# A change to a kernel

A Trainium2 kernel in raw Bass. Each change is traced through the code before it is run; then its result is given, and at the end why.

## The inputs

From the reference program:

~~~python
D_MODEL = 1024
BATCH = 1
SEQ = 512
DEPTH = 2
N_MIXERS = 2
N_CONV = (DEPTH + 1) // 2
N_ATTN = DEPTH // 2
CONV_WIDTH = 31
N_HEADS = 16
HEAD_DIM = D_MODEL // N_HEADS
BLOCK_Q = 128
PEER_HEADS = 8
PEER_DQ = 256
PEER_DQH = PEER_DQ // 2
N_KEYS = 128
N_EXPERTS = N_KEYS * N_KEYS
PEER_TOPK = 16
PEER_CHUNK = 128
ADA_CHUNKS = 6
EPS = 1e-6
kernel_name = 'hybrid_conv_stickbreak_peer_adaln'
_drawn_inputs = setup_inputs
def setup_inputs(seed: int = 0) -> dict:
    key = jax.random.key(seed)
    ks = jax.random.split(key, 24)
    D = D_MODEL
    n = jax.random.normal
    f = jnp.float32
    inv = D ** -0.5
    return {
        'x': n(ks[0], (BATCH, SEQ, D), f),
        'c': n(ks[1], (BATCH, D), f),
        'ada_w': n(ks[2], (DEPTH, D, ADA_CHUNKS * D), f) * (0.5 * inv),
        'ada_b': n(ks[3], (DEPTH, ADA_CHUNKS * D), f) * 0.01,
        'norm_mix_g': 1.0 + 0.02 * n(ks[4], (DEPTH, D), f),
        'norm_ffn_g': 1.0 + 0.02 * n(ks[5], (DEPTH, D), f),
        'cv_w_in': n(ks[6], (N_CONV, D, 2 * D), f) * inv,
        'cv_b_in': n(ks[7], (N_CONV, 2 * D), f) * 0.01,
        'cv_w_dw': n(ks[8], (N_CONV, CONV_WIDTH, D), f) * CONV_WIDTH ** -0.5,
        'cv_b_dw': n(ks[9], (N_CONV, D), f) * 0.01,
        'cv_ln_g': 1.0 + 0.02 * n(ks[10], (N_CONV, D), f),
        'cv_ln_b': n(ks[11], (N_CONV, D), f) * 0.01,
        'cv_w_out': n(ks[12], (N_CONV, D, D), f) * inv,
        'cv_b_out': n(ks[13], (N_CONV, D), f) * 0.01,
        'sb_w_qkv': n(ks[14], (N_ATTN, D, 3 * N_HEADS * HEAD_DIM), f) * inv,
        'sb_w_o': n(ks[15], (N_ATTN, N_HEADS * HEAD_DIM, D), f) * (N_HEADS * HEAD_DIM) ** -0.5,
        'pk_w_q': n(ks[16], (DEPTH, D, PEER_HEADS * PEER_DQ), f) * inv,
        'pk_keys': n(ks[17], (DEPTH, PEER_HEADS, 2, N_KEYS, PEER_DQH), f) * PEER_DQH ** -0.5,
        'pk_u': n(ks[18], (DEPTH, N_EXPERTS, D), f) * inv,
        'pk_v': n(ks[19], (DEPTH, N_EXPERTS, D), f),
        'final_g': 1.0 + 0.02 * n(ks[20], (D,), f),
    }
def setup_inputs(seed=0):
    import zlib
    import numpy as np
    out = dict(_drawn_inputs(seed))
    spreads = {}
    factors = {'norm_mix_g': 2.736,
     'cv_b_in': 4.221,
     'cv_b_dw': 3.205,
     'cv_ln_g': 2.922,
     'cv_ln_b': 4.126,
     'cv_b_out': 3.014,
     'final_g': 2.939}
    for name, (base, spread) in spreads.items():
        noise = np.random.default_rng([zlib.crc32(name.encode()), seed]).standard_normal(out[name].shape)
        drawn = base * np.exp(spread * noise) if base else spread * noise
        out[name] = __import__('jax').numpy.asarray(drawn.astype(out[name].dtype))
    for name, factor in factors.items():
        out[name] = (out[name] * factor).astype(out[name].dtype)
    return out
~~~

## The kernel

This version passes the check below. Parts that the changes do not touch are left out, as marked.

~~~python
from contextlib import ExitStack, contextmanager
import concourse.bass as bass
from concourse import mybir
F32 = mybir.dt.float32
I32 = mybir.dt.int32
U32 = mybir.dt.uint32
U16 = mybir.dt.uint16
BF16 = mybir.dt.bfloat16
ALU = mybir.AluOpType
ACT = mybir.ActivationFunctionType
AX = mybir.AxisListType
P = 128
D = 1024
SEQ = 512
DEPTH = 2
KB = D // P
TILES = SEQ // P
HALF = 2 * P
WIDTH = 31
HEADS = 16
HD = D // HEADS
PAIRS = HEADS // 2
PH = 8
NK = 128
TOPK = 16
PICKS = PH * TOPK
# ... lines 27 to 31 left out
NC = 256
CHUNK = KB * NC
UR = 8
VR = 4
BATCH = 8
BATCHES = PICKS // BATCH
ROUNDS = 2
ROUND = NK // ROUNDS
GROUP = 8
GROUPS = HALF // GROUP
SPARE = 2
QUAD = 4
PER_BATCH = NK // (2 * BATCHES)
# ... lines 45 to 52 left out
STRIP = 32
STRIPS = P // STRIP
# ... lines 55 to 60 left out
CHAIN = ([("glu", 0, h, i) for h in range(2) for i in range(8)] +
# ... lines 62 to 75 left out
OF_ADA = {_a: _n for _n, _a in enumerate(ADA)}
SH1, SC1, G1, SH2, SC2, G2 = range(0, ADA_CHUNKS, D // NC)
class Steps:
    def __init__(self, engine, sem, met):
        self.engine, self.sem, self.met, self.count, self.static = engine, sem, met, 0, 0
    def apart(self):
        self.engine.sem_inc(self.met, 1)
    def __call__(self, instruction):
        instruction.then_inc(self.sem, 1)
        self.count = self.count + 1
        self.static += 1
        self.engine.wait_ge(self.sem, self.count)
    def behind(self, instruction):
        instruction.then_inc(self.sem, 1)
        self.engine.wait_ge(self.sem, self.count)
        self.count = self.count + 1
        self.static += 1
    def free(self, instruction):
        instruction.then_inc(self.sem, 1)
        self.count = self.count + 1
        self.static += 1
# ... lines 97 to 106 stand in the diff
assert GROUP * ROUND <= 512 and BATCHES % 2 == 0 and SPARE * QUAD == GROUP and QUAD * ROUND == HALF
def build(nc, a, out):
    with ExitStack() as ctx:
        def sb(name, shape, dt=F32):
            return ctx.enter_context(nc.sbuf_tensor(name, shape, dt))
        def ps(name):
            return ctx.enter_context(nc.psum_tensor(name, [P, 512], F32))
        def sem(name):
            return ctx.enter_context(nc.semaphore(name))
        x = sb("x", [P, TILES, D])
        mod_rows = sb("mod_rows", [P, 3 * D])
        g1_row = mod_rows[:, 0:D]
        g2_row = sb("g2_row", [P, D])
        u_rows = sb("u_rows", [P, UR, D])
        v_rows = sb("v_rows", [P, VR, D])
        weights = sb("weights", [P, 2, CHUNK])
        h_rows = sb("h_rows", [P, 2, D])
        h_t = sb("h_t", [P, KB, HALF])
        scratch = sb("scratch", [P, 3 * D])
        region = sb("region", [P, (SPARE + ROUND) * HALF])
# ... lines 127 to 132 left out
        ident = sb("ident", [P, P])
# ... lines 134 to 142 left out
        iota_keys = sb("iota_keys", [P, NK])
# ... lines 144 to 146 left out
        idx_now = sb("idx_now", [P, 2, 2, BATCH], I32)
# ... lines 148 to 158 left out
        gate_max = sb("gate_max", [P, 2, 2, PH])
        gate_sum = sb("gate_sum", [P, 2, 2, PH])
        gate_inv = sb("gate_inv", [P, 2, 2, PH])
        xn = scratch[:, 0:D]
        qs = scratch[:, D:2 * D].rearrange("p (s n) -> p s n", s=2)
        y_tmps = scratch[:, 2 * D:3 * D].rearrange("p (c n) -> p c n", c=2)
        y_tmp = scratch[:, 2 * D + 512:3 * D]
        hot2 = scratch[:, 0:2 * GROUP * NK].rearrange("p (s t n) -> p s t n", s=2, t=GROUP)
        hot1 = scratch[:, 2 * GROUP * NK:2 * GROUP * (NK + ROUND)].rearrange("p (s t n) -> p s t n", s=2, t=GROUP)
# ... lines 168 to 173 stand in the diff
               [u_rows[:, i:i + 2, :].rearrange("p r n -> p (r n)") for i in range(0, UR, 2)] + ada_slots)
        sub_keys = u_rows[:, 0:2, :].rearrange("p r n -> p (r n)")
        scores = [u_rows[:, 2:6, :].rearrange("p r n -> p (r n)").rearrange("p (t n) -> p t n", t=2),
                  v_rows[:, 0:4, :].rearrange("p r n -> p (r n)").rearrange("p (t n) -> p t n", t=2)]
        h_w = u_rows[:, 6:8, :].rearrange("p r n -> p (r n)").rearrange("p (k t) -> p k t", k=KB)
        columns_of = [h_t, h_w]
        keys_t = region[:, 0:4096].rearrange("p (k t) -> p k t", k=KB)
        values = region[:, 4096:8192].rearrange("p (t n) -> p t n", t=TILES)
        q_t = region[:, 8192:10240].rearrange("p (k t) -> p k t", k=KB)
        room = [[region[:, 10240 + i * 2048:10240 + (i + 1) * 2048] for i in range(3)],
                [r.rearrange("p r n -> p (r n)") for r in (u_rows[:, 2:4, :], v_rows[:, 0:2, :], u_rows[:, 4:6, :])]]
        beta_of, stay_of = ([r[i].rearrange("p (e t n) -> p e t n", e=2, t=2) for r in room] for i in (0, 2))
        a_t_of = [r[1].rearrange("p (e j q) -> p e j q", e=2, q=HALF) for r in room]
        PAST = WIDTH - 1
        LONG = PAST + SEQ
        u_t = region[:, 0:KB * LONG].rearrange("p (k t) -> p k t", k=KB)
        c_ts = [region[:, 4336 + i * 2048:6384 + i * 2048].rearrange("p (k t) -> p k t", k=KB) for i in range(2)]
        ln_rstd = region[:, 8432:8688]
        b_out_row = region[0:1, 8704:9728]
        c_sq = region[:, 12800:14848].rearrange("p (k t) -> p k t", k=KB)
        final_row = region[:, 0:1024]
        rank_room = [region[:, 10240:12288], u_rows[:, 2:4, :].rearrange("p r n -> p (r n)")]
        chosen_of = [r[:, 1024:1536].bitcast(BF16).rearrange("p (k n) -> p k n", k=TOPK) for r in rank_room]
        gates_0 = region[:, SPARE * HALF:].rearrange("p (i t) -> p i t", t=HALF)
        gates_1 = region[:, 0:ROUND * HALF].rearrange("p (q i r) -> p q i r", i=ROUND, r=QUAD)
        out_e = [ps(f"out_e{i}") for i in range(4)]
        acc = [ps("acc0"), ps("acc1")]
        mid = [ps("mid0"), ps("mid1")]
        turned = [acc[0], acc[1], mid[1]]
        UNITS = 2 * HEADS
        AFTER = FIRST
        PROJECTED = ((0, 1), (2,), (3, 4), (5,), (6, 7), (8,), (), ())
        def keys_seen(tt):
# ... lines 207 to 212 stand in the diff
            return cols[:, at:at + size] if i is None else cols[:, i + at:i + at + n]
        cols_in, b_out_in, final_in, keys_in = map(sem, ("cols_in", "b_out_in", "final_in", "keys_in"))
        x_in = [sem(f"x_in{h}") for h in range(2)]
        consts_ready = sem("consts_ready")
        weights_in = [sem(f"weights_in{i}") for i in range(2)]
        bias_in = sem("bias_in")
        now_in = [sem(f"now_in{i}") for i in range(NOW)]
        now_used = sem("now_used")
        ada_in = [sem(f"ada_in{i}") for i in range(2)]
        late_in = [sem(f"late_in{i}") for i in range(2)]
        late_used = sem("late_used")
        spare_in = [sem(f"spare_in{i}") for i in range(SPARES)]
        acc_full, acc_free, ada_used = sem("acc_full"), sem("acc_free"), sem("ada_used")
        c_silu_ready, c_pad_ready, strips_ready, ada_full, ada_ready, cols_full, rows_full, mod_ready, rows_ready, back_full = map(
            sem, ("c_silu_ready", "c_pad_ready", "strips_ready", "ada_full", "ada_ready", "cols_full", "rows_full", "mod_ready",
                  "rows_ready", "back_full"))
        root_ready, rstd_ready, xn_ready, xn_t_full, h_t_ready, h_rows_ready = map(
            sem, ("root_ready", "rstd_ready", "xn_ready", "xn_t_full", "h_t_ready", "h_rows_ready"))
        conv_ready, mean_full, centred, squared, var_full, dev_ready, normed, silu_ready = map(
            sem, ("conv_ready", "mean_full", "centred", "squared", "var_full", "dev_ready", "normed", "silu_ready"))
        scores_full, scores_ready = map(sem, ("scores_full", "scores_ready"))
# ... lines 234 to 239 stand in the diff
        u_in = [sem(f"u_in{i}") for i in range(UR)]
        v_in = [sem(f"v_in{i}") for i in range(VR)]
        u_used, v_used = sem("u_used"), sem("v_used")
        dots_ready, gelu_ready, acts_ready, x_dense, x_gather = map(
            sem, ("dots_ready", "gelu_ready", "acts_ready", "x_dense", "x_gather"))
        utab_in = [sem(f"utab_in{i}") for i in range(2)]
        vtab_in = [sem(f"vtab_in{i}") for i in range(2)]
        picks_t_full, picks_t_ready, hots_ready, hots_marked, hots_weighed, gates_full, gates_ready = map(
            sem, ("picks_t_full", "picks_t_ready", "hots_ready", "hots_marked", "hots_weighed", "gates_full", "gates_ready"))
        e_dots_full, e_gelu_ready, e_act_ready, vtab_used = map(
            sem, ("e_dots_full", "e_gelu_ready", "e_act_ready", "vtab_used"))
        act_steps, dve_steps, pool_steps = sem("act_steps"), sem("dve_steps"), sem("pool_steps")
        pool_waits_met, dve_waits_met = sem("pool_waits_met"), sem("dve_waits_met")
        last_root_ready, out_ready, stored = sem("last_root_ready"), sem("out_ready"), sem("stored")
        LAST = (2, 3, 0, 1)
        CREDIT = 2
        U_CREDIT, V_CREDIT = BATCH, BATCH
        def full(stage, l, h, i):
            return NUMBER[stage, l, h, i] + 1
        def free(stage, l, h, i):
            return CREDIT + NUMBER[stage, l, h, i] + 1
        def half_no(l, h):
            return 2 * l + h
        def norm_no(l, h, which, tt):
            return ((l * 2 + which) * 2 + (1 - h if l and not which else h)) * 2 + tt
        def normed_rows(h, which, tt):
            return h_rows[:, tt, :] if which and h else xn
        N_NORMS = 4 * 2 * DEPTH
# ... lines 268 to 273 stand in the diff
        def _(sp):
            sp.dma_start(cols[:, :], a["cols"]).then_inc(cols_in, 16)
            src = {("ada", 0): a["ada0"], ("ada", 1): a["ada1"], ("glu", 0): a["w_in"], ("out", 0): a["w_out"],
                   ("pk", 0): a["pk0"], ("qkv", 1): a["w_qkv"], ("out", 1): a["w_o"], ("pk", 1): a["pk1"]}
            def load(n):
                stage, l, h, i = CHAIN[n]
                if (stage, l, h) == ("qkv", 1, 1) and i in AHEAD:
                    sp.wait_ge(vtab_used, l * NK - 1 + n % 2)
                elif n >= 2:
# ... lines 283 to 285 left out
                sp.dma_start(weights[:, n % 2, :], src[stage, l][i, :, :]).then_inc(weights_in[n % 2], 16)
            def load_ada(l, i):
                n = OF_ADA[l, i]
                sp.wait_ge(*((ada_used, n - 1) if n >= 2 else (now_used, NOW)))
                sp.dma_start(ada_slots[n % 2], src["ada", l][i, :, :]).then_inc(ada_in[n % 2], 16)
# ... lines 291 to 297 left out
            def tables(l):
# ... lines 299 to 301 left out
                def v_in_(i, s):
                    sp.dma_start(weights[:, s, D:2 * D], a["pk_v"][bass.ds((i + l * NK) * NK, NK), :]).then_inc(vtab_in[s], 16)
# ... lines 304 to 332 left out
            for n in range(len(CHAIN)):
# ... lines 334 to 336 left out
                at = CHAIN[n]
# ... lines 338 to 345 left out
                if at[:3] == ("pk", 0, 1) and at[3] < SPARES:
                    sp.dma_start(spare_slots[at[3]], a["ada1"][ADA_CHUNKS - LATE - SPARES + at[3], :, :]).then_inc(spare_in[at[3]], 16)
# ... lines 348 to 354 left out
            sp.wait_ge(e_act_ready, DEPTH * NK)
# ... lines 356 to 361 left out
        def _(pool):
            steps = Steps(pool, pool_steps, pool_waits_met)
            steps(nc.gpsimd.memset(ident[:, :], 0.0))
            steps(nc.gpsimd.affine_select(out=ident[:, :], in_=ident[:, :], compare_op=ALU.not_equal, fill=1.0,
                                          base=0, pattern=[[-1, P]], channel_multiplier=1))
            steps(nc.gpsimd.memset(keep_past[:, :], 1.0))
            steps(nc.gpsimd.affine_select(out=keep_past[:, :], in_=keep_past[:, :], compare_op=ALU.is_gt, fill=0.0,
                                          base=0, pattern=[[-1, P]], channel_multiplier=1))
            steps(nc.gpsimd.memset(not_past[:, :], 0.0))
            steps(nc.gpsimd.affine_select(out=not_past[:, :], in_=not_past[:, :], compare_op=ALU.is_gt, fill=1.0,
                                          base=0, pattern=[[-1, P]], channel_multiplier=1))
            steps(nc.gpsimd.memset(ones_mean[:, :], 1.0 / D))
            steps(nc.gpsimd.iota(iota_keys[:, :], pattern=[[1, NK]], base=0, channel_multiplier=0,
# ... lines 375 to 378 left out
            def stage_indices(q, b, par, dst):
                steps(nc.gpsimd.tensor_copy(idx_now[:, dst, par, :], pick_idx[:, q % 2, bass.ds(b * BATCH, BATCH)]))
            def u_row(q, b, par, r):
                pool.wait_ge(u_used, (b + q * BATCHES) * BATCH + (r + 1 + U_CREDIT - UR))
                steps.apart()
                nc.gpsimd.indirect_dma_start(u_rows[:, r, :], None, a["pk_u"], bass.IndirectOffsetOnAxis(
                    ap=idx_now[:, 0, par, r:r + 1], axis=0)).then_inc(u_in[r], 16)
            def v_row(q, b, par, r):
                pool.wait_ge(v_used, (b + q * BATCHES) * BATCH + (r + 1 + V_CREDIT - VR))
                steps.apart()
                nc.gpsimd.indirect_dma_start(v_rows[:, r % VR, :], None, a["pk_v"], bass.IndirectOffsetOnAxis(
                    ap=idx_now[:, 1, par, r:r + 1], axis=0)).then_inc(v_in[r % VR], 16)
            def indices(q, b, par, dst):
                pool.wait_ge(*((u_used, (b + q * BATCHES) * BATCH + (1 + U_CREDIT - BATCH)) if dst == 0 else
# ... lines 393 to 399 stand in the diff
                for r in range(BATCH):
# ... lines 401 to 406 stand in the diff
                nc.gpsimd.iota(iota_places, pattern=[[1, TOPK], [0, 4 * TOPK]], base=0, channel_multiplier=0,
                               allow_small_or_imprecise_dtypes=True).then_inc(iota_ready, 1)
            def look_up(l, h, head):
                number = PK[l, h] + head
                tt_op, ts_op, copy = nc.gpsimd.tensor_tensor, nc.gpsimd.tensor_scalar, nc.gpsimd.tensor_copy
                chosen = chosen_of[h]
                here = slice(head * TOPK, (head + 1) * TOPK)
                pool.wait_ge(found, number + 1)
                steps(copy(top_f[:, :, :, :], top_i[:, number % 3]))
                for tc in range(4):
                    lists = chosen[:, :, tc * TOPK:(tc + 1) * TOPK]
                    steps.free(tt_op(lists, lists, top_f[:, tc // 2, tc % 2, :].unsqueeze(2).to_broadcast([P, TOPK, TOPK]), ALU.mult))
                steps.settle()
                left = TOPK
                while left > 2:
                    left //= 2
                    steps(tt_op(chosen[:, 0:left], chosen[:, 0:left], chosen[:, left:2 * left], ALU.add))
                steps(tt_op(best_of[:, :, :, :].rearrange("p t c i -> p (t c i)"), chosen[:, 0], chosen[:, 1], ALU.add))
                if h:
                    steps(ts_op(pre_idx[:, :, :], best_of[:, :, 0, :], float(NK), float(l * NK * NK), ALU.mult, ALU.add))
                    last = tt_op(pick_idx[:, :, here], pre_idx[:, :, :], best_of[:, :, 1, :], ALU.add)
# ... lines 428 to 431 left out
            def mask_past(pair):
                for e in range(2):
                    for tt in range(2):
                        pool.wait_ge(sigs_ready, UNITS + 4 * pair + 2 * e + tt + 1)
                        n = keys_seen(tt)
                        for rows, fill in ((stay_of, 1.0), (beta_of, 0.0)):
                            own = rows[pair % 2][:, e, tt, n - P:n]
                            last = nc.gpsimd.affine_select(out=own, in_=own, compare_op=ALU.is_gt, fill=fill, base=0,
                                                           pattern=[[-1, P]], channel_multiplier=1)
                        last.then_inc(masked, 1)
            for q in range(2 * DEPTH):
                if q % 2 == 0:
                    l = q // 2
                    number_places(l)
                    for h in range(2):
                        for head in range(PH):
                            if (l, h, head) == (1, 0, AFTER):
# ... lines 449 to 459 stand in the diff
                both(q, BATCHES - 1, 1, (q + 1, 0) if q % 2 == 0 else None)
        @block.tensor
        def _(pe):
            pe.sem_inc(acc_free, CREDIT)
            pe.sem_inc(scores_ready, CREDIT)
            pe.sem_inc(gates_ready, CREDIT)
            pe.sem_inc(gates_full, CREDIT)
# ... lines 467 to 512 left out
            def ada_chunk(n, chunk, to, first):
                window = STRIP - 1 - n
                for k in range(KB):
                    at = k % STRIPS * STRIP
# ... lines 517 to 520 left out
            def beside(stage, l, h, i):
                for layer, n in BESIDE.get((stage, l, h, i), ()):
                    at = OF_ADA[layer, n]
                    pe.wait_ge(ada_in[at % 2], 16 * (at // 2 + 1))
                    ada_chunk(n, ada_slots[at % 2], out_e[1 - layer], n == (0 if layer else NOW)).then_inc(ada_used, 1)
# ... lines 526 to 571 left out
            def score(l, h, i, bank=None):
# ... lines 573 to 576 left out
                for tt in range(2):
                    for c in range(2):
                        at = tt * 2 * NK + c * NK
                        last = nc.tensor.matmul(to[:, at:at + NK], qs[:, i % 2, c * HALF + tt * P:c * HALF + (tt + 1) * P],
                                                sub_keys[:, i * (2 * NK) + c * NK:i * (2 * NK) + (c + 1) * NK], start=True, stop=True)
                last.then_inc(scores_full, 1)
# ... lines 583 to 706 left out
            def peer(l):
                pe.wait_ge(scores_ready, PK[l, 1] + PH + CREDIT)
                pe.wait_ge(looked_up, PK[l, 0] + PH)
                pe.wait_ge(picks_ready, 4 * l + 2)
                pe.wait_ge(ada_ready, 3)
                pe.wait_ge(h_rows_ready, 2 * l + 2)
# ... lines 713 to 739 stand in the diff
                                                start=True, stop=True)
                    last.then_inc(gates_full, 1)
                def u_block(pair, s):
                    pe.wait_ge(utab_in[s], pair * 16 + (dense_no(l, 0) // 2 + 1) * 16)
                    n = pair * 2 + (dense_no(l, 0) + s)
                    if type(n) is not int or n >= 2:
                        pe.wait_ge(e_gelu_ready, n - 1)
                    for k in range(KB):
                        last = nc.tensor.matmul(acc[s][:, 0:HALF], weights[:, s, k * P:(k + 1) * P], h_t[:, k, :],
                                                start=k == 0, stop=k == KB - 1)
                    last.then_inc(e_dots_full, 1)
                def v_block(pair, s, stop=False):
                    pe.wait_ge(vtab_in[s], pair * 16 + (dense_no(l, 0) // 2 + 1) * 16)
                    pe.wait_ge(e_act_ready, pair * 2 + (dense_no(l, 0) + s + 1))
                    for tt in range(2):
                        for c in range(2):
                            last = nc.tensor.matmul(out_e[2 * tt + c][:, :], e_act[:, s, tt * P:(tt + 1) * P],
# ... lines 757 to 765 stand in the diff
                    for n in range(2):
                        u_block(i * 2 + n, 1)
                        gates_group(i + GROUPS // 2, n)
                        v_block(i * 2 + n, 0)
                        u_block(i * 2 + (n + 1), 0)
                        v_block(i * 2 + n, 1)
                with pe.Fori((ROUNDS - 1) * ROUND // 2, NK // 2 - 1) as pair:
# ... lines 773 to 775 left out
                u_block(NK // 2 - 1, 1)
                v_block(NK // 2 - 1, 0)
                v_block(NK // 2 - 1, 1, True)
            pe.wait_ge(c_pad_ready, 1)
            for i in range(NOW):
                pe.wait_ge(now_in[i], 16)
                ada_chunk(i, now[i], out_e[0], i == 0).then_inc(now_used, 1)
                if i >= NOW - 2:
                    first_turn(i - (NOW - 2))
            ada_bias_in(0, out_e[0])
            spread_columns(0, mid[0])
# ... lines 787 to 825 left out
            for n in range(LATE):
                pe.wait_ge(late_in[n % 2], 16 * (n // 2 + 1))
                ada_chunk(ADA_CHUNKS - LATE + n, weights[:, n % 2, :], out_e[0], False).then_inc(late_used, 1)
# ... lines 829 to 856 left out
        def _(act):
# ... lines 858 to 861 left out
            def roots(h, t, ready=lambda tt: None):
# ... lines 863 to 865 left out
                nc.scalar.activation(root[:, h, :], sumsq[:, h, :], ACT.Sqrt, scale=1.0 / D, bias=eps_col[:, :]).then_inc(root_ready, 1)
            def scaled(h, which, tt):
                nc.scalar.activation(normed_rows(h, which, tt), x[:, 2 * h + tt, :], ACT.Copy, scale=rstd[:, h, tt:tt + 1]).then_inc(xn_ready, 1)
# ... lines 869 to 907 left out
            def glu(h, i):
                m = NUMBER["glu", 0, h, i]
                act.wait_ge(acc_full, full("glu", 0, h, i))
# ... lines 911 to 927 left out
            def take(h, j, kind):
                i = kind * 4 + j
                m = NUMBER["qkv", 1, h, i]
                act.wait_ge(acc_full, full("qkv", 1, h, i))
# ... lines 932 to 934 left out
                nc.scalar.activation(to, two, ACT.Copy).then_inc(acc_free, 1)
            def first_attention():
                def sigmoids(pair):
                    for e in range(2):
                        for tt in range(2):
                            n = (tt + 1) * P
                            act.wait_ge(z_full, 4 * pair + 3 + e)
                            for to, sign in ((stay_of, -1), (beta_of, 1)):
                                last = nc.scalar.activation(to[pair % 2][:, e, tt, 0:n], out_e[2 * e][:, tt * P:tt * P + n], ACT.Sigmoid,
                                                            scale=sign * HD ** -0.5)
# ... lines 945 to 953 left out
                def pair_out(pair):
                    act.wait_ge(o_full, pair + 1)
                    nc.scalar.activation(q_t[:, pair, :], mid[pair % 2][:, 0:HALF], ACT.Copy).then_inc(o_ready, 1)
# ... lines 957 to 967 left out
            def second_attention():
                def sigmoids(pair):
                    for e in range(2):
                        for tt in range(2):
                            n = keys_seen(tt)
                            act.wait_ge(z_full, UNITS + 4 * pair + 2 * tt + e + 1)
                            for to, sign in ((stay_of, -1), (beta_of, 1)):
                                last = nc.scalar.activation(to[pair % 2][:, e, tt, 0:n], out_e[2 * e + tt][:, 0:n], ACT.Sigmoid,
                                                            scale=sign * HD ** -0.5)
# ... lines 977 to 985 left out
                def pair_out(pair):
                    act.wait_ge(o_full, PAIRS + pair + 1)
                    nc.scalar.activation(q_t[:, pair, :], mid[0][:, 0:HALF], ACT.Copy).then_inc(o_ready, 1)
                act.wait_ge(looked_up, PK[1, 0] + FIRST)
# ... lines 990 to 997 left out
            def take_q(l, h, i):
                act.wait_ge(acc_full, full("pk", l, h, i))
                nc.scalar.activation(qs[:, i % 2, :], acc[NUMBER["pk", l, h, i] % 2][:, :], ACT.Copy).then_inc(acc_free, 1)
            def take_scores(l, h, i, bank=None):
                act.wait_ge(scores_full, PK[l, h] + i + 1)
# ... lines 1003 to 1005 left out
            def select(l, h, heads=range(PH), between={}):
                for i in heads:
# ... lines 1008 to 1010 left out
                    elif i != 1:
                        take_scores(l, h, max(i - 1, 0))
                    if i in between:
                        between[i]()
                if not (l and h):
                    take_scores(l, h, heads[-1])
            def take_back(l, tt):
                act.wait_ge(back_full, 2 * l + tt + 1)
                for c in range(2):
                    last = nc.scalar.activation(h_rows[:, tt, c * 512:(c + 1) * 512], out_e[2 + c][:, :], ACT.Copy)
# ... lines 1021 to 1023 left out
                    j = 2 * half_no(l, h) + tt
                    act.wait_ge(best_ready, j + 1)
                    nc.scalar.activation(pick_gate[:, h, tt, :], pick_gate[:, h, tt, :], ACT.Exp).then_inc(exp_ready, 1)
            def row_gelu(q, b):
                act.wait_ge(dots_ready, b + (q * BATCHES + 1))
                at = bass.ds(b * BATCH, BATCH)
# ... lines 1030 to 1044 stand in the diff
                        act.wait_ge(e_act_ready, i * 4 + (dense_no(l, 0) + 2 * s + 1))
# ... lines 1046 to 1066 stand in the diff
                    def blocks(b):
                        for n in range(PER_BATCH):
                            act.wait_ge(e_dots_full, b * PER_BATCH + (dense_no(l, g) + n + 1))
                            nc.scalar.activation(e_act[:, n % 2, :], acc[n % 2][:, 0:HALF], ACT.Gelu).then_inc(e_gelu_ready, 1)
                            if g == 0 and n % 2:
                                take_gates(1, b, n // 2)
                    with act.Fori(0, BATCHES - 1) as b:
                        blocks(b)
                        row_gelu(q, b + 1)
                    blocks(BATCHES - 1)
                    if g == 0:
                        row_gelu(q + 1, 0)
            def ada(part):
                act.wait_ge(ada_full, part + 1)
                nc.scalar.activation(ada_rows[:, :], out_e[part % 2][:, 0:NC], ACT.Copy).then_inc(ada_ready, 1)
# ... lines 1082 to 1148 left out
        def _(dve):
            steps = Steps(dve, dve_steps, dve_waits_met)
            tt_op, ts_op = nc.vector.tensor_tensor, nc.vector.tensor_scalar
# ... lines 1152 to 1168 left out
            def residual(l, h, i):
                m = NUMBER["out", l, h, i]
                dve.wait_ge(acc_full, full("out", l, h, i))
                dve.wait_ge(acc_free, free("out", l, h, i) - 1)
                at = slice(i * NC, (i + 1) * NC)
                both = y_tmp[:, :].rearrange("p (t n) -> p t n", t=2)
# ... lines 1175 to 1177 left out
                tt_op(to, to, both, ALU.add).then_inc(acc_free, 1)
# ... lines 1179 to 1197 left out
            wide = [P, KB // 2, HALF]
# ... lines 1199 to 1209 left out
            def attention(h):
                def head_weights(head, par, e):
                    keys = [(2 * h + tt + 1) * P for tt in range(2)]
                    stay, beta = stay_of[par], beta_of[par]
                    for tt, n in enumerate(keys):
                        if h:
                            dve.wait_ge(masked, head * 2 + (tt + 1))
                            continue
                        dve.wait_ge(sigs_ready, head * 2 + (tt + 1))
                        own = slice(n - P, n)
# ... lines 1220 to 1225 left out
                    for tt, n in enumerate(keys):
                        if tt:
                            steps.settle()
                        tt_op(beta[:, e, tt, 0:n - 1], beta[:, e, tt, 0:n - 1], stay[:, e, tt, 1:n], ALU.mult).then_inc(a_ready, 1)
# ... lines 1230 to 1242 left out
            def choose(h, number):
                if number:
                    dve.wait_ge(looked_up, number)
                if number % (2 * PH) == 0:
                    dve.wait_ge(iota_ready, number // (2 * PH) + 1)
                steps.behind(tt_op(chosen_of[h], place_i[:, :, :, :].rearrange("p t c i -> p (t c i)").unsqueeze(1)
                                   .to_broadcast([P, TOPK, 4 * TOPK]), iota_places, ALU.is_equal))
            def rank(l, h, head, between=None, marked=False):
# ... lines 1251 to 1261 left out
                def list_(tt, c):
                    at = head * (2 * NK) + c * NK
# ... lines 1264 to 1269 left out
                dve.wait_ge(scores_ready, number + 1 + CREDIT)
# ... lines 1271 to 1325 left out
            def u_dot(q, b, r):
                dve.wait_ge(u_in[r], (b + q * BATCHES) * 16 + 16)
                stt_op(out=u_rows[:, r, :], in0=u_rows[:, r, :], scalar=1.0, in1=h_rows[:, q % 2, :], op0=ALU.mult, op1=ALU.mult,
                       accum_out=dots[:, bass.ds(b * BATCH + r, 1)]).then_inc(u_used, 1)
            def dots_done(q, b):
                dve.wait_ge(u_used, (b + q * BATCHES) * BATCH + (BATCH + U_CREDIT))
                dve.sem_inc(dots_ready, 1)
            def weigh(q, b):
                dve.wait_ge(gelu_ready, b + (q * BATCHES + 1))
                at = bass.ds(b * BATCH, BATCH)
                tt_op(acts[:, at], acts[:, at], pick_gate[:, 1, q % 2, at], ALU.mult).then_inc(acts_ready, 1)
                dve.wait_ge(acts_ready, b + (q * BATCHES + 1))
            def v_add(q, b, r):
                n = (b + q * BATCHES) * BATCH + r
                dve.wait_ge(v_in[r % VR], (b + q * BATCHES) * (16 * BATCH // VR) + 16 * (r // VR + 1))
                dve.wait_ge(v_used, n + V_CREDIT)
                stt_op(out=y[:, :], in0=v_rows[:, r % VR, :], scalar=acts[:, bass.ds(b * BATCH + r, 1)], in1=y[:, :],
                       op0=ALU.mult, op1=ALU.add).then_inc(v_used, 1)
            def add_gather(g, c):
                half = slice(c * 512, (c + 1) * 512)
                steps(tt_op(y_tmp[:, :], y[:, half], g2_row[:, half], ALU.mult))
                steps(tt_op(x[:, 2 + g, half], x[:, 2 + g, half], y_tmp[:, :], ALU.add))
            def peer(l):
                dve.wait_ge(picks_t_ready, l + 1)
                def hots(i, s):
                    dve.wait_ge(gates_full, i * 2 + ((l * ROUNDS + 1) * GROUPS + s + 1))
                    tokens = bass.ds(i * (2 * GROUP) + s * GROUP, GROUP)
                    wide = [P, GROUP, ROUND]
                    full = [P, GROUP, NK]
                    steps.free(tt_op(hot1[:, s, :, :], iota_keys[:, ROUND:2 * ROUND].unsqueeze(1).to_broadcast(wide),
                                     pick_t[:, 0, tokens].unsqueeze(2).to_broadcast(wide), ALU.is_equal))
                    steps.behind(tt_op(hot2[:, s, :, :], iota_keys[:, :].unsqueeze(1).to_broadcast(full),
# ... lines 1358 to 1384 stand in the diff
                    steps(nc.vector.memset(y[:, :], 0.0))
                    dve.wait_ge(gates_ready, (l * ROUNDS + g + 1) * GROUPS + CREDIT)
                    def four(b, after):
                        weigh(q, b)
                        for n in range(PER_BATCH):
                            e_now = e_act[:, n % 2, :]
                            if g == 0:
                                gate = region[:, bass.ds(b * (PER_BATCH * HALF) + (SPARE + n) * HALF, HALF)]
                            else:
                                gate = gates_1[:, :, bass.ds(b * PER_BATCH + n, 1), :]
                                e_now = e_now.rearrange("p (q r) -> p q r", r=QUAD).unsqueeze(2)
                            dve.wait_ge(e_gelu_ready, b * PER_BATCH + (dense_no(l, g) + n + 1))
                            tt_op(e_now, e_now, gate, ALU.mult).then_inc(e_act_ready, 1)
                            if g == 0 and n % 2 == 0:
                                hots(b, n // 2)
                            for r in range(n * BATCH // PER_BATCH, (n + 1) * BATCH // PER_BATCH):
                                if after:
                                    u_dot(*after, r)
                                v_add(q, b, r)
                        if after:
                            dots_done(*after)
# ... lines 1406 to 1409 left out
                    dve.wait_ge(gates_full, (l + 1) * ROUNDS * GROUPS + CREDIT)
# ... lines 1411 to 1413 left out
            def add_dense(l, tt):
                dve.wait_ge(vtab_used, (l + 1) * NK)
                for c in range(2):
                    steps.behind(tt_op(y_tmps[:, c, :], out_e[2 * tt + c][:, :], g2_row[:, c * 512:(c + 1) * 512], ALU.mult))
                for c in range(2):
                    half = slice(c * 512, (c + 1) * 512)
# ... lines 1420 to 1424 left out
            nc.vector.tensor_copy(c_pad[:, :, STRIP - 1:STRIP], c_act[:, :].unsqueeze(2)).then_inc(c_pad_ready, 1)
# ... lines 1426 to 1508 left out
            for n, t in enumerate(LAST):
                dve.wait_ge(last_root_ready, n + 1)
                steps(nc.vector.reciprocal(rstd[:, t // 2, t % 2:t % 2 + 1], root[:, t // 2, t % 2:t % 2 + 1]))
                stt_op(out=x[:, t, :], in0=x[:, t, :], scalar=rstd[:, t // 2, t % 2:t % 2 + 1], in1=final_row, op0=ALU.mult,
                       op1=ALU.mult).then_inc(out_ready, 1)
# ... lines 1514 to 1549 left out
~~~

## The check

Each version is built for the chip and then run in the instruction-level simulator with its race detector on. The run must end, and the outputs must be finite and agree with the reference within bounds. A version can fail by a data race, a semaphore race, a deadlock, NaN or inf, wrong values, a read of memory that it has not written, or a refusal by the build. The simulator fills memory that was never written with NaN and refuses most reads of bytes that still belong to an earlier tile.

## Change 1, to the kernel above

~~~diff
--- before.py
+++ after.py
@@ -97,10 +97,10 @@
     def settle(self):
         self.engine.wait_ge(self.sem, self.count)
     @contextmanager
-    def loop(self, times, per):
+    def loop(self, times, per, start=0):
         base, static = self.count, self.static
-        with self.engine.Fori(0, times) as i:
-            self.count = i * per + base
+        with self.engine.Fori(start, start + times) as i:
+            self.count = i * per + (base - start * per)
             yield i
             assert self.static - static == per, (self.static - static, per)
         self.count, self.static = base + times * per, static + times * per
@@ -168,6 +168,8 @@
         y = mod_rows[:, 0:D]
         pick_t = mod_rows[:, D:D + 3 * HALF].rearrange("p (m t) -> p m t", m=3)
         e_act = mod_rows[:, 2 * D:2 * D + 2 * HALF].rearrange("p (s t) -> p s t", s=2)
+        pool_hot2 = mod_rows[:, 2 * D:3 * D].rearrange("p (t n) -> p t n", t=GROUP)
+        pool_hot1 = region[:, 0:GROUP * ROUND].rearrange("p (t n) -> p t n", t=GROUP)
         ada_slots = [v_rows[:, i:i + 2, :].rearrange("p r n -> p (r n)") for i in range(0, VR, 2)]
         spare_slots = [region[:, at:at + CHUNK] for at in (0, 2048, 4336, 6384, 12800, 14848)]
         now = ([weights[:, i, :] for i in range(2)] +
@@ -207,6 +209,7 @@
             return (2 + tt + 1) * P
         first_banks = [mid, [acc[1], out_e[3]]]
         first_turned = [out_e[2:4], acc]
+        turned_picks = [out_e[0][:, 0:HALF], out_e[0][:, HALF:2 * HALF], out_e[1][:, 0:HALF]]
         mean, var = out_e[1][:, 0:HALF], out_e[2][:, 0:HALF]
         def col(name, i=None, n=1):
             at, size = COLS[name]
@@ -234,6 +237,7 @@
         found, looked_up, best_ready, exp_ready, picks_ready = map(
             sem, ("found", "looked_up", "best_ready", "exp_ready", "picks_ready"))
         masked = sem("masked")
+        pool_hots_ready = sem("pool_hots_ready")
         iota_ready = sem("iota_ready")
         z_full, sigs_ready, a_ready, a_t_full, a_t_ready, o_full, o_ready = map(
             sem, ("z_full", "sigs_ready", "a_ready", "a_t_full", "a_t_ready", "o_full", "o_ready"))
@@ -268,6 +272,15 @@
         PK = {(l, h): half_no(l, h) * 8 for l in range(DEPTH) for h in range(2)}
         quarters = [slice(0, KB // 2), slice(KB // 2, KB)]
         block = ctx.enter_context(nc.Block())
+        FOURTH = 4
+        ITERS = GROUPS // FOURTH
+        OWN = GROUPS - ITERS
+        def own_no(n):
+            return n // FOURTH * (FOURTH - 1) + n % FOURTH
+        def group_of(m):
+            return m // (FOURTH - 1) * FOURTH + m % (FOURTH - 1)
+        def by_pool(n):
+            return n % FOURTH == FOURTH - 1
         def dense_no(l, g, i=0):
             return (l * ROUNDS + g) * ROUND + i
         @block.sync
@@ -393,7 +406,7 @@
                                (v_used, (b + q * BATCHES) * BATCH + (1 + V_CREDIT - BATCH))))
                 steps.apart()
                 stage_indices(q, b, par, dst)
-            def both(q, b, par, after):
+            def both(q, b, par, after, between={}):
                 indices(q, b, par, 1)
                 if after:
                     indices(*after, 1 - par, 0)
@@ -401,6 +414,19 @@
                     if after:
                         u_row(*after, 1 - par, r)
                     v_row(q, b, par, r)
+                    if r in between:
+                        between[r]()
+            def fourth_hots(l, j):
+                n = j * FOURTH + FOURTH - 1
+                if j:
+                    pool.wait_ge(gates_full, l * ROUNDS * GROUPS + CREDIT + n - FOURTH + 1)
+                else:
+                    pool.wait_ge(picks_t_ready, l + 1)
+                for t in range(GROUP):
+                    key_1, key_2, gate = (pick_t[:, m, n * GROUP + t:n * GROUP + t + 1] for m in range(3))
+                    nc.gpsimd.tensor_scalar(pool_hot2[:, t, :], iota_keys[:, :], key_2, None, ALU.is_equal)
+                    last = nc.gpsimd.tensor_scalar(pool_hot1[:, t, :], iota_keys[:, 0:ROUND], key_1, gate, ALU.is_equal, ALU.mult)
+                last.then_inc(pool_hots_ready, 1)
             def number_places(l):
                 if l:
                     pool.wait_ge(v_used, 2 * l * PICKS + V_CREDIT)
@@ -449,11 +475,22 @@
                                 for pair in range(PAIRS):
                                     mask_past(pair)
                             look_up(l, h, head)
-                    pool.wait_ge(scores_full, PK[l, 1] + 8)
-                    indices(q, 0, 0, 0) if q else stage_indices(q, 0, 0, 0)
-                    for r in range(BATCH):
+                            if h and head == PH - 3:
+                                pool.wait_ge(scores_full, PK[l, 1] + PH)
+                                indices(q, 0, 0, 0) if q else stage_indices(q, 0, 0, 0)
+                                u_row(q, 0, 0, 0)
+                            elif h and head == PH - 2:
+                                u_row(q, 0, 0, 1)
+                    fourth_hots(l, 0)
+                    for r in (2, 3, 4):
                         u_row(q, 0, 0, r)
-                with steps.loop(BATCHES // 2 - 1, 4) as i:
+                    fourth_hots(l, 1)
+                    for r in (5, 6, 7):
+                        u_row(q, 0, 0, r)
+                    fourth_hots(l, 2)
+                    both(q, 0, 0, (q, 1), {r: lambda j=3 + r: fourth_hots(l, j) for r in range(ITERS - 3)})
+                    both(q, 1, 1, (q, 2))
+                with steps.loop(BATCHES // 2 - 1 - (q % 2 == 0), 4, int(q % 2 == 0)) as i:
                     for par in range(2):
                         both(q, i * 2 + par, par, (q, i * 2 + (par + 1)))
                 both(q, BATCHES - 2, 0, (q, BATCHES - 1))
@@ -713,27 +750,29 @@
                 for m in range(3):
                     for tt in range(2):
                         src = pick_key[:, tt, m, :] if m < 2 else pick_gate[:, 0, tt, :]
-                        at = m * HALF + tt * P
-                        last = nc.tensor.transpose(mid[at // 512][:, at % 512:at % 512 + P], src, ident[:, :])
+                        last = nc.tensor.transpose(turned_picks[m][:, tt * P:(tt + 1) * P], src, ident[:, :])
                 last.then_inc(picks_t_full, 1)
                 def clear(c):
                     nc.tensor.matmul(out_e[c][:, :], zero_row[0:1, :], zero_row[0:1, 0:1].to_broadcast([1, 512]), start=True, stop=False)
-                for c in range(3):
-                    clear(c)
-                pe.wait_ge(picks_t_ready, l + 1)
-                def first_gates(i, s):
-                    n = i * 2 + (l * ROUNDS * GROUPS + s)
-                    pe.wait_ge(hots_ready, n + 1)
-                    pe.wait_ge(hots_weighed, i * 2 + (l * GROUPS + s + 1))
-                    pe.wait_ge(gates_ready, n + 1)
+                clear(2)
+                def first_gates(n):
+                    m = own_no(n)
+                    if by_pool(n):
+                        pe.wait_ge(pool_hots_ready, l * ITERS + n // FOURTH + 1)
+                        ones, twos = pool_hot1, pool_hot2
+                    else:
+                        pe.wait_ge(hots_ready, l * (OWN + GROUPS) + m + 1)
+                        pe.wait_ge(hots_weighed, l * OWN + m + 1)
+                        ones, twos = hot1[:, m % 2], hot2[:, m % 2]
+                    pe.wait_ge(gates_ready, l * ROUNDS * GROUPS + n + 1)
                     for t in range(GROUP):
                         first = t if t < GROUP // 2 else t - 1
-                        last = nc.tensor.matmul(first_banks[s][t // 4][:, t % 4 * NK:(t % 4 + 1) * NK], hot2[:, s, t, :],
-                                                hot1[:, s, first:first + 2, :].rearrange("p t n -> p (t n)"), start=True, stop=True)
+                        last = nc.tensor.matmul(first_banks[n % 2][t // 4][:, t % 4 * NK:(t % 4 + 1) * NK], twos[:, t, :],
+                                                ones[:, first:first + 2, :].rearrange("p t n -> p (t n)"), start=True, stop=True)
                     last.then_inc(gates_full, 1)
                 def gates_group(i, s):
                     n = i * 2 + (l * ROUNDS * GROUPS + s)
-                    pe.wait_ge(hots_ready, n + 1)
+                    pe.wait_ge(hots_ready, i * 2 + (l * ROUNDS * GROUPS + s + 1 - (l + 1) * ITERS))
                     pe.wait_ge(gates_ready, n + 1)
                     for t in range(GROUP):
                         last = nc.tensor.matmul(mid[s][:, t * ROUND:(t + 1) * ROUND], hot2[:, s, t, :], hot1[:, s, t, :],
@@ -757,9 +796,11 @@
                                                     weights[:, s, D + c * 512:D + (c + 1) * 512], start=False, stop=stop)
                     last.then_inc(vtab_used, 1)
                 u_block(0, 0)
-                with pe.Fori(0, GROUPS // 2) as i:
-                    for s in range(2):
-                        first_gates(i, s)
+                for n in range(GROUPS):
+                    first_gates(n)
+                pe.wait_ge(picks_t_ready, l + 1)
+                for c in range(2):
+                    clear(c)
                 pe.wait_ge(gates_ready, (l * ROUNDS + 1) * GROUPS + CREDIT)
                 clear(3)
                 with pe.Fori(0, ROUND // 4) as i:
@@ -1030,15 +1071,15 @@
                 nc.scalar.activation(acts[:, at], dots[:, at], ACT.Gelu).then_inc(gelu_ready, 1)
             def peer(l):
                 act.wait_ge(picks_t_full, l + 1)
-                nc.scalar.activation(pick_t[:, 0:2, :].rearrange("p m t -> p (m t)"), mid[0][:, :], ACT.Copy)
-                nc.scalar.activation(pick_t[:, 2, :], mid[1][:, 0:HALF], ACT.Copy).then_inc(picks_t_ready, 1)
+                nc.scalar.activation(pick_t[:, 2, :], turned_picks[2], ACT.Copy)
+                nc.scalar.activation(pick_t[:, 0:2, :].rearrange("p m t -> p (m t)"), out_e[0][:, :], ACT.Copy).then_inc(picks_t_ready, 1)
                 exps(l, 1)
                 def take_gates(g, i, s):
                     act.wait_ge(gates_full, i * 2 + ((l * ROUNDS + g) * GROUPS + s + 1 + CREDIT))
                     if g == 0:
                         for c, bank in enumerate(first_banks[s]):
                             last = nc.scalar.activation(
-                                gates_0[:, :, bass.ds(i * (2 * GROUP) + s * GROUP + c * (GROUP // 2), GROUP // 2)],
+                                gates_0[:, :, (2 * i + s) * GROUP + c * (GROUP // 2):(2 * i + s) * GROUP + (c + 1) * (GROUP // 2)],
                                 bank[:, :].rearrange("p (t i) -> p i t", i=NK)[:, c * ROUND:(c + 1) * ROUND, :], ACT.Copy)
                         last.then_inc(gates_ready, 1)
                     else:
@@ -1046,21 +1087,20 @@
                         nc.scalar.activation(gates_1[:, bass.ds(i * (2 * SPARE) + s * SPARE, SPARE), :, :],
                                              mid[s][:, :].rearrange("p (q r i) -> p q i r", q=SPARE, r=QUAD), ACT.Copy
                                              ).then_inc(gates_ready, 1)
-                def weigh_hots(i, s):
-                    act.wait_ge(hots_marked, i * 2 + (l * GROUPS + s + 1))
+                def weigh_hots(m):
+                    act.wait_ge(hots_marked, l * OWN + m + 1)
                     for t in range(GROUP // 2, GROUP):
-                        last = nc.scalar.activation(hot1[:, s, t, :], hot1[:, s, t, :], ACT.Copy,
-                                                    scale=pick_t[:, 2, bass.ds(i * (2 * GROUP) + (s * GROUP + t), 1)])
+                        token = group_of(m) * GROUP + t
+                        last = nc.scalar.activation(hot1[:, m % 2, t, :], hot1[:, m % 2, t, :], ACT.Copy,
+                                                    scale=pick_t[:, 2, token:token + 1])
                     last.then_inc(hots_weighed, 1)
                 act.wait_ge(picks_t_ready, l + 1)
-                for s in range(2):
-                    weigh_hots(0, s)
-                with act.Fori(0, GROUPS // 2 - 1) as i:
-                    for s in range(2):
-                        take_gates(0, i, s)
-                        weigh_hots(i + 1, s)
-                for s in range(2):
-                    take_gates(0, GROUPS // 2 - 1, s)
+                for m in range(2):
+                    weigh_hots(m)
+                for n in range(GROUPS):
+                    take_gates(0, n // 2, n % 2)
+                    if not by_pool(n) and own_no(n) + 2 < OWN:
+                        weigh_hots(own_no(n) + 2)
                 row_gelu(2 * l, 0)
                 for g in range(ROUNDS):
                     q = 2 * l + g
@@ -1358,27 +1398,26 @@
                                        pick_t[:, 1, tokens].unsqueeze(2).to_broadcast(full), ALU.is_equal))
                     tt_op(hot1[:, s, :, :], hot1[:, s, :, :], pick_t[:, 2, tokens].unsqueeze(2).to_broadcast(wide), ALU.mult
                           ).then_inc(hots_ready, 1)
-                def first_hots(i, s):
-                    dve.wait_ge(gates_full, i * 2 + (l * ROUNDS * GROUPS + s + 1))
-                    tokens = bass.ds(i * (2 * GROUP) + s * GROUP, GROUP)
-                    own = bass.ds(i * (2 * GROUP) + s * GROUP, GROUP // 2)
+                def first_hots(m):
+                    n, s = group_of(m), m % 2
+                    dve.wait_ge(gates_full, l * ROUNDS * GROUPS + (n + 1 if m < 2 else group_of(m - 2) + 1 + CREDIT))
+                    tokens = slice(n * GROUP, (n + 1) * GROUP)
+                    own = slice(n * GROUP, n * GROUP + GROUP // 2)
                     wide, full, half = [P, GROUP, ROUND], [P, GROUP, NK], [P, GROUP // 2, ROUND]
                     tt_op(hot1[:, s, :, :], iota_keys[:, 0:ROUND].unsqueeze(1).to_broadcast(wide),
-                          pick_t[:, 0, tokens].unsqueeze(2).to_broadcast(wide), ALU.is_equal).then_inc(hots_marked, 1)
+                          turned_picks[0][:, tokens].unsqueeze(2).to_broadcast(wide), ALU.is_equal).then_inc(hots_marked, 1)
                     tt_op(hot2[:, s, :, :], iota_keys[:, :].unsqueeze(1).to_broadcast(full),
-                          pick_t[:, 1, tokens].unsqueeze(2).to_broadcast(full), ALU.is_equal)
-                    dve.wait_ge(hots_marked, i * 2 + (l * GROUPS + s + 1))
+                          turned_picks[1][:, tokens].unsqueeze(2).to_broadcast(full), ALU.is_equal)
+                    dve.wait_ge(hots_marked, l * OWN + m + 1)
                     mine = hot1[:, s, 0:GROUP // 2, :]
-                    tt_op(mine, mine, pick_t[:, 2, own].unsqueeze(2).to_broadcast(half), ALU.mult).then_inc(hots_ready, 1)
+                    tt_op(mine, mine, turned_picks[2][:, own].unsqueeze(2).to_broadcast(half), ALU.mult).then_inc(hots_ready, 1)
                 dve.wait_ge(h_rows_ready, 2 * l + 2)
-                pairs = GROUPS // 2 // BATCH
-                for r in range(BATCH):
-                    with dve.Fori(r * pairs, (r + 1) * pairs) as i:
-                        for s in range(2):
-                            first_hots(i, s)
-                    if r == 0:
+                for j in range(ITERS):
+                    for m in range(j * (FOURTH - 1), (j + 1) * (FOURTH - 1)):
+                        first_hots(m)
+                    if j == 0:
                         softmax(l, 1)
-                    u_dot(2 * l, 0, r)
+                    u_dot(2 * l, 0, j)
                 dots_done(2 * l, 0)
                 for g in range(ROUNDS):
                     q = 2 * l + g
~~~

### Trace

1. The diff, hunk by hunk.
- `loop` gains `start`; count becomes `i*per + (base - start*per)`.
- New views: `pool_hot2` = mod_rows[2D:3D], `pool_hot1` = region[0:512].
- `turned_picks`: out_e[0] halves and out_e[1][0:256].
- New semaphore `pool_hots_ready`.
- FOURTH=4, ITERS=8, OWN=24, with `own_no`, `group_of`, `by_pool`.
- Pool: `both` gets `between`; new `fourth_hots`; early `u_row` 0 and 1; q-even batches 0 and 1 unrolled.
- PE: transposes go to out_e[0]/out_e[1]; clears of 0 and 1 move later; first gates are unrolled over 32 groups.
- ACT: copies from `turned_picks`; `weigh_hots` per own group.
- DVE: `first_hots(m)` reads picks from PSUM; `u_dot` follows each trio of groups.

2. `loop`. For q even, times = 8-1-1 = 6 and start = 1, so i = 1..6 and batches 2..13 run; 0 and 1 come before, 14 and 15 after. At i=1 the count equals base. Each `both` makes two `steps` calls, so per=4 holds. For q odd, start=0 and the old arithmetic returns. This closes.

3. Views. `pool_hot2` is 8*128 = 1024 columns and `pool_hot1` is 8*64 = 512. `gates_0` starts at SPARE*HALF = 512, so it does not touch `pool_hot1`. Does `e_act` (mod_rows[2D:2D+512]) collide with `pool_hot2`? ACT writes `e_act` only in `blocks`, after `take_gates(0, 15, 1)`, whose `gates_full` wait covers group 31, the last PE reader. No collision. `pick_t` ends at D+768, below 2D.

4. `turned_picks`. Do PE clears overwrite picks that DVE still reads? `clear(0)` and `clear(1)` follow `first_gates(30)`, where own_no(30) = 23 and PE waits `hots_ready, l*56 + 24`; that increment sits on the last DVE read of out_e[1] for m=23. ACT's reads are covered by `pe.wait_ge(picks_t_ready, l + 1)`. The first banks are mid, acc[1] and out_e[3], and the live `clear` is on out_e[2], so PE stays off out_e[0] and out_e[1] meanwhile. Each DVE operation has one PSUM input, and the Trainium skill's PSUM page allows at most one for VectorE. Before the transposes, `pe.wait_ge(ada_ready, 3)` covers the ada reads of out_e[0]. Closed.

5. Own-group counters. m=0 waits gates_full 1 and m=1 waits 2; the initial credit is 2. m=2 (group 2, slot 0) waits group_of(0)+3 = 3, so group 0 is finished. m=23 (group 30, slot 1) waits group_of(21)+3 = 28+3 = 31, so group 28 is finished. ACT re-weighs m+2 after taking group_of(m). In the second round, `gates_group` needs `hots_ready` l*64 + 32 + s+1 - (l+1)*8; at l=0 and i=s=0 that is 25, the first count after 24. At l=1 it is 81 = 56+24+1. These agree.

6. Early rows on Pool. At head 5 of h=1, `pool.wait_ge(scores_full, PK[l, 1] + PH)` protects `sub_keys` in u_rows[0:2]. `stage_indices` takes pick columns 0..7, head 0's picks, already looked up. Rows 2..7 remain after all look-ups, which protects `chosen_of[1]` in u_rows[2:4]. The tail of `look_up` is left out. Nothing printed objects.

7. Pool's order after the look-ups, for q=0, l=0. `fourth_hots(0,0)` waits picks_t_ready 1. Rows 2, 3, 4. `fourth_hots(0,1)` has n=7 and waits 2+7-4+1 = 6, so group 3 is finished. Rows 5, 6, 7. `fourth_hots(0,2)` waits 10, so group 7 is finished. From Pool, PE group 3 needs only pool_hots_ready 1, and DVE's first trios need only groups already reachable, so these three pass.

8. Then `both(q, 0, 0, (q, 1), {r: ... for r in range(ITERS - 3)})`: between holds r = 0..4, mapped to j = 3..7. Within the loop the order is `u_row(*after, 1 - par, r)`, `v_row(q, b, par, r)`, then `between[r]()`. Can each `u_row` pass? For b=1 it waits u_used 8 + (r+1), that is 9 at r=0: credit 8 plus u_dot 0, which DVE issues after trio 0. At r=4 it waits 13, u_dot 4 after trio 4; trio 4's last member m=14 waits group_of(12) = 16, which needs pool groups up to 15, j=3, already issued. These pass.

9. Can each `v_row` pass? `pool.wait_ge(v_used, (b + q * BATCHES) * BATCH + (r + 1 + V_CREDIT - VR))` with V_CREDIT=8 and VR=4 gives 5, 6, 7, 8 at r = 0..3, and 9 at r=4. What is the starting value? `v_add` for n=0 waits `n + V_CREDIT` = 8 before its own increment, and `number_places` waits 2*l*PICKS + V_CREDIT after a layer's adds, so v_used stands at 8 until the first `v_add`. Thus r = 0..3 pass, issuing j = 3, 4, 5, 6 after them. At r=4 Pool needs 9, one completed `v_add`; this is the reuse of v slot 4 % 4 = 0.

10. When does the first `v_add` come? Only in `four`, inside DVE's round loop, behind `dve.wait_ge(gates_ready, (l * ROUNDS + g + 1) * GROUPS + CREDIT)` = 32+2 = 34 for l=0, g=0. The count is 2 plus one per `take_gates`, so all 32 groups must be taken. ACT's take of group 31 waits gates_full 34, including PE group 31. by_pool(31) holds, so PE waits `pool_hots_ready, l * ITERS + n // FOURTH + 1` = 0+7+1 = 8. The eighth increment comes from `fourth_hots(0, 7)`, which Pool issues from between[4], after `v_row` r=4.

11. Is there an escape? Pool is at the `v_row` wait with pool_hots_ready at 7; no other printed line increments that semaphore. PE goes through group 30 and stops at 31. ACT stops at its take of group 31. DVE ends its eight trios and u_dots (rows 0..7 were issued in step 7), runs `dots_done`, and stops at gates_ready 33 of 34. v_used stays at 8. The cycle is Pool → DVE → ACT → PE → Pool, with no timing dependence.

12. Remaining places. The parity of groups alternates the banks through `n % 2`, with gates_ready n+1 freeing each pair two groups later. Pool reads `pick_t` in SBUF, not PSUM, which suits the Trainium skill's rule that GpSimd cannot touch PSUM. Nothing earlier in the run stands out.

13. Weighing: the PSUM move, hot-slot reuse and offset loop close by printed waits. The cycle of steps 9 to 11 is met in the first layer on every schedule: a wait for v_used 9 placed ahead of the last quarter of the hots that the first `v_add` itself depends on. The forecast is a deadlock.

Verdict before the run: it deadlocks (chance of passing: 3 in 100).

### Result

The version deadlocked.

~~~text
DeadlockException: Deadlock detected!
simulate(): machine quiescent with 9 timeline(s) still parked — deadlock:
  Core 0: PL waits for DVE, DVE waits for ACT, ACT waits for PE, PE waits for PL.
  The program has branches, so an instruction said to be still to come may never run.
  Core 0: PL is stuck at I-993 (EventSemaphore, just before kernel.py:402): v_used (Sem187) is 8 and must be >= 9. DVE I-12725 (TensorScalarPtr, kernel.py:1382) would add 1, but comes 22 instructions after I-12637, where DVE is stuck; 63 more instructions would add to it.
  Core 0: DVE is stuck at I-12637 (RegisterMove, just after kernel.py:1424): gates_ready (Sem203) is 33 and must be >= 34. ACT I-8423 (Activation, kernel.py:1081) would add 1, but comes 1 instruction after I-8422, where ACT is stuck; 40 more instructions would add to it.
  Core 0: ACT is stuck at I-8422 (Activation, kernel.py:1081): gates_full (Sem202) is 33 and must be >= 34. PE I-5536 (Matmult, kernel.py:770) would add 1, but comes 8 instructions after I-5528, where PE is stuck; 36 more instructions would add to it.
  Core 0: PE is stuck at I-5528 (EventSemaphore, just before kernel.py:770): pool_hots_ready (Sem165) is 7 and must be >= 8. PL I-1013 (TensorScalarPtr, kernel.py:428) would add 1, but comes 18 instructions after I-993, where PL is stuck
~~~

## Trying a fix

Steps 9 to 11 found it: Pool's v_used stop at 8 of 9 is `v_row` r=4, ahead of `between[4]`, which owes PE's eighth pool_hots_ready. A repair can issue j=7 before that wait; calling `between[r]` ahead of `v_row` does so in both layers.

~~~diff
--- before.py
+++ after.py
@@ -414,7 +414,7 @@
                     if after:
                         u_row(*after, 1 - par, r)
-                    v_row(q, b, par, r)
                     if r in between:
                         between[r]()
+                    v_row(q, b, par, r)
             def fourth_hots(l, j):
                 n = j * FOURTH + FOURTH - 1
~~~

At r=4 Pool needs u_used 13, given by `u_dot` 4, then gates_full 30, met once group 27 is done with j=6. So j=7 goes out without any `v_add`; group 31 completes, and the first `v_add` releases `v_row` r=4. Counts stay as they were, and layer 1 shifts alike. The risk is a race in the dense rounds or in layer 1, which the stopped run never reached; the printed waits there appear sound. Chance of passing: 87 in 100.

The patched version passed the check.

The run confirms that the program ends without a race and with right values in both layers; the patched version was not run on a chip. The patch cures the fault: j=7 now precedes the `v_row` that needed it. It also puts j=3 to 6 ahead of `v_row` r=0 to 3, which the cure did not need. Another place, not run, is the call: `fourth_hots(l, 3)` before `both`, then j=4 to 7 behind r=0 to 3.

## Why change 1 failed

On one in-order queue, work that a wait depends on must be issued ahead of that wait. The code's own semaphore arithmetic shows that the change broke this. Before the change DVE marked every group's hots itself, so none stood on Pool's queue behind a `v_row`. A chip would hang too (not run): the waits depend on each other under any timing, and the Trainium skill's page on hangs names unsatisfiable semaphore waits as a cause.

The trace in hindsight. The forecast was right, and for the real cause. Steps 9 and 10 decided it, and step 11's four stuck places are those of the message. Two slips do not bear on the forecast: step 11 says that rows 0..7 were issued in step 7, but rows 0 and 1 are issued during the look-ups, as step 6 has it; and step 13's "last quarter of the hots" is only the last of Pool's eight groups. Step 6 left the tail of `look_up` open as unseen; the failing run passed that point without objection before the halt, and the patched version passed whole. The result also shows Pool getting through the `u_row` wait of r=4, as step 8 forecast. The starting value of v_used was inferred in step 9 from printed waits, its credit line being left out; the message confirms it. The second-round counts of step 5 were not reached in the failing run; the patched version keeps those lines and passed with them.

To carry over. When work that feeds other engines stands among waits on one in-order queue, compute each wait's value and check that none needs an increment that can come only after work placed later on that queue.
